# A change to a kernel

A Trainium2 kernel in raw Bass. Each change is traced through the code before it is run; then its result is given, and at the end why.

## The inputs

From the reference program:

~~~python
D_MODEL = 1024
BATCH = 1
SEQ = 256
DEPTH = 2
HEAD_DIM = 64
BRANCH_WIDTH = 512
N_BRANCH = 4
SSM_HEADS = 8
SSM_HEAD_DIM = 64
SSM_INNER = SSM_HEADS * SSM_HEAD_DIM
SSM_GROUPS = 2
SSM_STATE = 128
SSM_CONV = 4
SSM_CHUNK = 256
SSM_CONV_CH = SSM_INNER + 2 * SSM_GROUPS * SSM_STATE
FOX_HEADS = 8
MOBA_HEADS = 8
MOBA_BLOCK = 256
MOBA_TOPK = 3
MOBA_Q_BLOCK = 64
DSA_HEADS = 8
IDX_HEADS = 4
IDX_DIM = 64
DSA_TOPK = 256
Q_BLOCK = 128
ROPE_THETA = 10000.0
FFN_HIDDEN = -(-8 * D_MODEL // (3 * 256)) * 256
EPS = 1e-6
IN_SPLITS = (
    SSM_INNER, SSM_INNER, SSM_GROUPS * SSM_STATE, SSM_GROUPS * SSM_STATE, SSM_HEADS,
    FOX_HEADS * HEAD_DIM, FOX_HEADS * HEAD_DIM, FOX_HEADS * HEAD_DIM, FOX_HEADS,
    MOBA_HEADS * HEAD_DIM, MOBA_HEADS * HEAD_DIM, MOBA_HEADS * HEAD_DIM,
    DSA_HEADS * HEAD_DIM, DSA_HEADS * HEAD_DIM, DSA_HEADS * HEAD_DIM,
    IDX_HEADS * IDX_DIM, IDX_DIM, IDX_HEADS,
)
D_IN = sum(IN_SPLITS)
CTX_LEN = 256
GRID_W = 64
A_HEADS = 4
def setup_inputs(seed=0):
    out = dict(first_inputs(seed))
    for name, value in second_inputs(seed + 1).items():
        if name != "x":
            out[name + "_2"] = value
    return out
def setup_inputs(seed=0):
    import zlib
    import numpy as np
    out = dict(_drawn_inputs(seed))
    spreads = {}
    factors = {'b_gate': 4.639,
     'norm1_g_2': 3.804,
     'ln_v_g_2': 6.679,
     'ln_v_b_2': 8.0,
     'b_s_2': 8.0,
     'q_norm_g_2': 8.0,
     'k_norm_g_2': 8.0,
     'lam_q1_2': 3.173,
     'lam_k1_2': 197.168,
     'lam_q2_2': 6.094,
     'lam_k2_2': 189.168,
     'subln_g_2': 5.692,
     'conv_b_2': 8.0,
     'ln_c_g_2': 8.0,
     'ln_c_b_2': 37.693,
     'ffn_conv_b_2': 8.0,
     'norm2_g_2': 3.944}
    for name, (base, spread) in spreads.items():
        noise = np.random.default_rng([zlib.crc32(name.encode()), seed]).standard_normal(out[name].shape)
        drawn = base * np.exp(spread * noise) if base else spread * noise
        out[name] = jnp.asarray(drawn.astype(out[name].dtype))
    for name, factor in factors.items():
        out[name] = (out[name] * factor).astype(out[name].dtype)
    return out
~~~

## The kernel

This version passes the check below. Parts that the changes do not touch are left out, as marked.

~~~python
import math
from contextlib import ExitStack
import numpy as np
import concourse.bass as bass
from concourse import mybir
ALU = mybir.AluOpType
ACT = mybir.ActivationFunctionType
F32 = mybir.dt.float32
F32R = mybir.dt.float32r
AX_X = mybir.AxisListType.X
P = 128
D = 1024
KD = D // P
# ... lines 14 to 20 left out
BW = HEADS * HD
C_Z, C_XBC, C_DT = 0, 512, 1536
C_FOX, C_FF = 1544, 3080
C_MOBA, C_DSA = 3088, 4624
# ... lines 25 to 35 left out
C_Q, C_K, C_V, C_C = 512, 1024, 1536, 2048
# ... lines 37 to 42 left out
SLAB_K = 2
# ... lines 44 to 46 left out
class Step:
    def __init__(self, kind, n=None, gain=None, x=None, sums0=None, out0=None, used=None, src=None, col=None,
                 waits=None, dst=None, kt=None, bank=None, hi=None, blocks=None, s=None, weight=None, layer=None, row=None,
                 w=None, act=None, tiles=None, banks=None, first=None, last=None, c=None, a=None, evac=None, turned=None,
                 ready=None, l=None, bank_t=None, xs=None, h=None, q=None, sums=None, ybanks=None, heads=None, g=None, br=None,
                 j=None, vcol=None, qt=None, mix=None, x0=None, f=None, war=None, silu=None, mc=None, gate=None, i=None,
                 k=None, lo=None, halves=None, sq0=None, ssq0=None, t=None, k0=None, sq=None, n0=None, pool=False, split=None,
                 d=None, parts=None, rest=None, after=()):
        self.kind = kind
        self.n, self.gain, self.x, self.sums0, self.out0, self.used, self.src, self.col, self.waits = n, gain, x, sums0, out0, used, src, col, waits
        self.dst, self.kt, self.bank, self.hi, self.blocks, self.s, self.weight, self.layer, self.row = dst, kt, bank, hi, blocks, s, weight, layer, row
        self.w, self.act, self.tiles, self.banks, self.first, self.last, self.c, self.a, self.evac = w, act, tiles, banks, first, last, c, a, evac
        self.turned, self.ready, self.l, self.bank_t, self.xs, self.h, self.q, self.sums, self.ybanks = turned, ready, l, bank_t, xs, h, q, sums, ybanks
        self.heads, self.g, self.br, self.j, self.vcol, self.qt, self.mix, self.x0, self.f = heads, g, br, j, vcol, qt, mix, x0, f
        self.war, self.silu, self.mc, self.gate, self.i, self.k, self.lo, self.halves, self.sq0 = war, silu, mc, gate, i, k, lo, halves, sq0
        self.ssq0, self.t, self.k0, self.sq, self.n0, self.pool, self.split, self.d = ssq0, t, k0, sq, n0, pool, split, d
        self.parts, self.rest, self.rounds = parts, rest, []
        self.after = list(after)
class Planner:
    def __init__(self):
        self.steps = []
# ... lines 68 to 81 left out
    def misc(self):
        return self.bank(self.free[self.tick("free_turn") % len(self.free)])
# ... lines 84 to 94 left out
    def now(self, name):
        return self.count.get(name, 0)
    def add(self, kind, **k):
        st = Step(kind=kind, **k)
# ... lines 99 to 101 left out
    return Step(kind="warm", n=n, waits=[("psum_free7", pl.uses[7])])
def drained(*banks):
    return [(f"psum_free{b}", k + 1) for b, k in banks]
def interleave(a, b):
    out, i = [], 0
    for n, s in enumerate(a):
# ... lines 108 to 112 left out
def weave(slabs, others):
    out, i = [], 0
    for at, st in others:
        while i < min(at, len(slabs)):
            out.append(slabs[i])
            i += 1
        out.append(st)
    return out + slabs[i:]
def riding(slabs, att, splits):
    heads = [n for n, st in enumerate(att) if st.kind == "attn_v"]
    return (slabs[:1] + att[:1] + slabs[1:2] + interleave(slabs[2:-3], att[1:heads[-1]]) + slabs[-3:-2] + att[heads[-1]:]
            + slabs[-2:-1] + splits + slabs[-1:])
def gemm(pl, weight, layer, act, tiles, nk, col0, width, evac, row0=0, kt0=0, ready=(), turned=False, order=None, parts=None, early=0, late=0,
         **more):
    steps = []
    order = order or range(0, nk, SLAB_K)
    hasdict = isinstance(ready, dict)
    held = []
    for c, (a, w) in enumerate(widths(width)):
        banks = []
        for _ in range(w // P if turned else tiles):
            banks.append(pl.gemm_bank())
        for at, k in enumerate(order):
            n = min(SLAB_K, nk - k)
            last = at == len(order) - 1
            st = Step(kind="slab", s=len(pl.slabs), weight=weight, layer=layer, row=row0 + k, n=n, col=col0 + a, w=w,
                      act=act, kt=kt0 + k, tiles=tiles, banks=banks, first=at == 0, last=last, c=c, a=a, evac=evac,
                      turned=turned, **more)
            st.ready = []
            if c == 0 and hasdict:
                st.ready = [w for i in range(n) for w in ready.get(k + i, [])]
            elif c == 0 and at == 0:
                st.ready = list(ready)
            if c == 0 and at < early or a + w == width and at >= len(order) - late:
                st.parts = parts
                held.append(Step(kind="slab_rest", rest=st, banks=banks))
                if isinstance(ready, list) and c == 0:
                    st.ready, held[-1].ready = ([w for i in range(n) for w in half.get(k + i, [])] for half in ready)
            elif isinstance(ready, list) and c == 0 and early:
                st.ready = [w for half in ready for i in range(n) for w in half.get(k + i, [])]
            b, use = banks[-1 if turned or not st.parts else st.parts[-1][-1]]
# ... lines 154 to 158 left out
            if held and (last or c == 0 and at == early - 1):
# ... lines 160 to 167 left out
            elif (pl.mod_queue or pl.mod_last) and tiles == 2 and st.s >= 3 * RING_W:
                if pl.mod_queue and at % 4 == 0 and at + 3 < len(order):
                    st.after = mod_ride(pl, pl.next_bank())
                elif at % 4 == 2:
                    st.after = mod_reader(pl, pl.next_bank())
    return steps
MOD_COLS = list(range(0, 2 * KD)) + list(range(3 * KD, 5 * KD))
MOD_GATES = (list(range(2 * KD, 3 * KD)), list(range(5 * KD, 6 * KD)))
# ... lines 176 to 178 left out
    st = Step(kind="slab", s=len(pl.slabs), weight="w_mod_2", layer=l, c=c, evac="mod", mc=n, banks=[pl.bank(bank)],
              first=True, last=True, war=pl.mod_reads[n - 2] if n >= 2 else [])
    b, use = st.banks[0]
    st.used = (f"psum_full{b}", use + 1)
# ... lines 183 to 185 left out
def mod_reader(pl, bank):
    if not pl.mod_last:
        return []
    st = pl.mod_last.pop(0)
    l, c, part = st.layer, st.c, st.c // KD
    bk = pl.bank(bank)
    pl.mod_reads.append([(f"psum_full{bk[0]}", bk[1] + 1)])
    if part in (2, 5):
        return [Step(kind="mod_gate", l=l, c=c, mc=st.mc, gate=part // 3, j=c % KD, waits=drained(*st.banks), banks=[bk])]
    steps = [Step(kind="mod_cols", l=l, c=c, mc=st.mc, waits=drained(*st.banks), banks=[bk])]
    if part in (1, 4) and c % KD == KD - 1:
        steps.append(Step(kind="mod_gain", l=l, i=part // 3, waits=drained(bk)))
    return steps
def plan_first(pl):
    pl.mod_queue = [(i, c) for i in range(DEPTH) for c in MOD_COLS]
    for l in range(DEPTH):
        def split(src, col, waits, dst, kt, blocks=2):
            bk = pl.misc()
            return Step(kind="split", src=src, col=col, waits=list(waits), dst=dst, kt=kt, bank=bk,
                        hi=pl.tick("split_hi"), blocks=blocks)
        def split_ready(ss):
            return {s.kt + i: drained(s.bank) for s in ss for i in range(s.blocks)}
        def norm(g):
            n = pl.tick("norms")
            x0 = pl.now("x_new")
            if n > 1:
                pl.steps.append(warm(pl, 14))
            ss = [split("x", 256 * i, [("x_new", x0 - 2 + 2 * (i // 2))], "act", 2 * i) for i in range(4)]
            for st in ss:
                st.gain = g
            pl.steps += ss
            pl.add("norm", n=n, x=x0)
            return n, split_ready(ss)
        def postnorm(g, out):
            n = pl.now("postnorms")
# ... lines 221 to 223 left out
            st = pl.add("postnorm", n=n, gain=g, x0=pl.now("x_new"), mix=drained(*out[-1].banks))
            pl.tick("x_new", 4)
        nm, ready = norm(2 * l)
        u = gemm(pl, "w_in", l, "act", 2, KD, 0, D_IN, "u", ready=ready, i=nm)
        per = KD // SLAB_K
# ... lines 229 to 242 left out
        for h in range(HEADS + 1):
            at = 37 + (5 * h + 2) // 4
            if h:
                head = dict(l=l, h=h - 1, q=l * HEADS + h - 1, ybanks=ybanks)
                ssm.append((at + (1 if h < HEADS else 0), Step(kind="ssm_m", **head)))
                ssm.append((at + 2, Step(kind="ssm_b", **head)))
            if h < HEADS:
                ssm.append((at, Step(kind="ssm_a", l=l, h=h, q=l * HEADS + h, bank=pl.bank(4 + h % 2),
# ... lines 251 to 254 left out
        def attention(br, qcol, waits):
            banks = [pl.bank(b) for b in FREE_BANKS]
            steps = [Step(kind="qkT", l=l, br=br, col=qcol, banks=banks, waits=waits)]
            base = pl.now("heads")
# ... lines 259 to 270 left out
        def gates(n, j):
            g = pl.now("gates")
            pl.tick("gates")
            return gemm(pl, "w_gate", l, "act", 2, KD, n * D + j * NW, NW, "gate", g=g, br=n, j=j, i=nm,
                        war=[("merged", merged.get(g - 2, 0))])
        def proj(n, j, ready):
            g = base_gate + 2 * n + j
            ps = gemm(pl, "w_branch", l, "y%d" % (n % 2), 2, BW // P, j * NW, NW, "proj", row0=n * (BW // P),
                      ready=ready, g=g, br=n, j=j)
# ... lines 280 to 282 left out
        base_gate = pl.now("gates")
        fox, _ = attention("fox", C_FOX, u_upto(C_FOX + 2 * BW))
        fox_splits = branch_splits(1, head_out(fox))
        pl.steps += weave(u, ssm)
        given = drained(*[st.bank for st in ssm_splits])
        rope = [Step(kind="rope", n=3 * l + n, col=c, heads=h, waits=u_upto(D_IN) + given)
                for n, (c, h) in enumerate(((C_MOBA, 16), (C_DSA, 16), (C_IQ, 5)))]
# ... lines 290 to 300 left out
        moba, _ = attention("moba", C_MOBA, roped[:1])
        beside = []
        for st in moba:
            beside += [st] + ([keep.pop(0)] if st.kind == "attn_v" and keep else [])
        moba_splits = branch_splits(2, head_out(moba))
        dsa, _ = attention("dsa", C_DSA, roped[1:2])
        dsa_splits = branch_splits(3, head_out(dsa))
        y = [drained(*[s.bank for s in ss]) for ss in (ssm_splits, fox_splits, moba_splits, dsa_splits)]
        g = gates(0, 0)
        pl.steps += weave(g, [(2, Step(kind="ssm_norm", l=l))] + [(4, st) for st in ssm_splits + rope])
# ... lines 311 to 316 left out
        for st in pl.slabs[first:]:
            st.pool = st.evac != "mod" and st.s % 3 == 0
        half = proj(3, 0, y[3])
        ms = [split("scr", 256 * g, [("merged", pl.now("merged") + 2 * (g // 2))], "ym", 2 * g) for g in range(4)]
        pl.steps += half + weave(gates(3, 1), [(2, st) for st in ms[:2]]) + proj(3, 1, y[3])
        out = gemm(pl, "w_out", l, "ym", 2, KD, 0, D, "mix", ready=split_ready(ms))
        pl.steps += weave(out, [(2, st) for st in ms[2:]])
        postnorm(2 * l, out)
        nm, ready = norm(2 * l + 1)
        hidden, waiting, ups = [], [], {}
        pl.last_ffn, pl.x_ffn = len(pl.slabs), pl.now("x_new")
        for c, (a, w) in enumerate(widths(FFN)):
            f = pl.now("hidden")
            pl.tick("hidden")
            g = gemm(pl, "w_ffn_in", l, "act", 2, KD, a, w, "silu", ready=ready if c == 0 else (), f=f, i=nm,
                     war=drained(*ups[c - 2]) if c >= 2 else [])
            pl.steps += interleave(g, waiting)
            up = gemm(pl, "w_ffn_in", l, "act", 2, KD, FFN + a, w, "up", f=f, i=nm, silu=g[0].banks,
# ... lines 335 to 339 left out
                st = split("hb%d" % (f % 2), k, drained(*ups[c]), "hid", (a + k) // P, min(2, (w - k) // P))
                st.c = c
                waiting.append(st)
            hidden += waiting
        out = gemm(pl, "w_ffn_out", l, "hid", 2, KF, 0, D, "mix", ready=split_ready(hidden))
        pl.steps += weave(out, [(3, st) for st in waiting])
        pl.last_out = out
        postnorm(2 * l + 1, out)
def plan_second(pl):
    assert not pl.mod_queue and not pl.mod_last
    pl.mod_bank, pl.mod_gap, pl.turns = 7, 2, (0, 1, 2, 3)
    def ending(root, splits):
        two = pl.steps[-2:]
        del pl.steps[-2:]
        pl.steps += [root] + two[:1] + splits[:2] + two[1:]
        return Step(kind="res_rest", rest=two[1].rest)
    for l in range(DEPTH):
        T = 4 if l == 0 else 2
        pl.x_start[l] = pl.now("x_new")
        def norm(i, tiles, sums, first=False):
            n = pl.tick("roots2")
            root = Step(kind="norm2", n=n, tiles=tiles, x=pl.now("x_new"), sums=sums, first=first)
            out = pl.tick("xn_out", len(tiles))
            ss = [Step(kind="modsplit", l=l, i=i, k=k, tiles=tiles, bank=pl.misc(), waits=[("xn_out", out)], lo=pl.tick("mod_lo"),
                       q=pl.tick("mod_half"), last=k in (2, KD - 2)) for k in range(0, KD, 2)]
            return root, ss, {st.k + i: [("mod_lo", st.lo)] for st in ss for i in range(2)}
        def between(ss):
            return [(0, st) for st in ss[:4]] + [(1, st) for st in ss[4:6]] + [(2, st) for st in ss[6:]]
        lat, ctx = [0, 1], [2, 3]
        now = pl.now("norm2_sums")
        if l == 0:
            root, c, of_ctx = norm(0, ctx, pl.tick("norm2_sums", 4))
            for at, st in zip((9, 12, 13, 14, 15, 16), [Step(kind="ctx_sums", n=now), root] + c):
                at = pl.steps.index(pl.last_out[at])
                pl.steps[at:at] = [st]
            root, a, of_lat = norm(0, lat, pl.tick("norm2_sums", 4), first=True)
            ss = [(0, root), (3, a[0]), (3, a[1]), (4, a[2]), (4, a[3])]
            ready = [of_ctx, of_lat]
        else:
# ... lines 379 to 421 stand in the diff
        pl.tick("units", len(units))
        made = {}
        pl.turns = (0, 1)
        for i in range(len(units) + 3):
            behind = []
            for kind, u in (("att2_s", i), ("att2_v", i - 3), ("att2_t", i - 2), ("att2_e", i), ("att2_m", i - 1)):
                if not 0 <= u < len(units):
                    continue
                t, h = units[u]
                banks = {"att2_s": (4, 5) if u % 2 else (6, 7), "att2_m": (), "att2_e": (), "att2_t": (2,), "att2_v": (3,)}[kind]
                st = Step(kind=kind, l=l, t=t, h=h, q=base + u, k0=0 if t < 2 else 2, banks=[pl.bank(b) for b in banks])
                made[kind, u] = st
                if kind == "att2_e":
                    st.banks = made["att2_s", u].banks
                if kind == "att2_s":
                    st.waits = drained(*qkt.banks)
                elif kind == "att2_m":
                    st.waits = drained(*made["att2_s", u].banks)
                elif kind == "att2_v":
                    st.waits = drained(*made["att2_t", u].banks) + landed(gv)
                att.append(st)
                if kind == "att2_v":
                    behind += pending[:1]
                    del pending[:1]
                    if h == B_HEADS - 1:
                        subs.append(Step(kind="subln", l=l, t=t, n=pl.tick("subs"), waits=drained(st.banks[0])))
                        behind.append(subs[-1])
                        for part in ("subln_root", "subln_scale"):
                            pending.append(Step(kind=part, l=l, t=t, n=subs[-1].n))
            att += behind
        att += pending
        pl.mod_queue = [(l, c) for c in MOD_GATES[0]]
        stream = mod_ride(pl, pl.gemm_turn()) + mod_ride(pl, pl.gemm_turn())
        for i in range(2, KD + 2):
# ... lines 456 to 461 stand in the diff
            if i == 4:
                cback = Step(kind="cback", l=l, tiles=T, banks=[pl.gemm_bank() for i in range(T // 2)])
                cln = ln(C_C, 2, drained(*cback.banks))
                stream += [cback, cln[0]]
            if i == 6:
                stream += [cln[1], Step(kind="csilu", l=l, tiles=T, n=cln[0].n)]
        pl.steps += interleave(stream, att)
        pl.turns = (0, 1, 2, 3)
        order = [0, 1, 6, 7, 2, 3, 4, 5]
        cols = [0, P] + [C_Q + P * i for i in range(4)] + [C_C, C_C + P]
        done = {0: drained(*agate.banks), 6: [("csilu_out", l + 1)], 2: [("subln_out", subs[-1].n)]}
        ss = [Step(kind="ysplit", l=l, k=k, col=cols[k], tiles=T, bank=pl.misc(), waits=done.get(k, []),
                   hi=pl.tick("split2_hi")) for k in order]
        def residual(weight, act, nk, g, ready, summed, others=(), order=None):
            out = gemm(pl, weight, l, act, T, nk, 0, D, "res", ready=ready, g=g, order=order, parts=[lat, ctx],
                       late=3 if T == 4 else 0)
            for st in out:
                if st.last:
                    st.x0, st.sums, st.l = pl.now("x_new"), pl.now("norm2_sums"), summed
                    pl.tick("x_new", T)
                    if summed:
                        pl.tick("norm2_sums", T)
            pl.steps += weave(out, others)
        residual("w_out_2", "act2", KD, 0, {st.k: drained(st.bank) for st in ss}, True, between(ss), order[::SLAB_K])
        now = pl.now("norm2_sums")
        if T == 4:
            root, a, ready = norm(1, lat, now - 2)
            rest = ending(root, a)
            root, b, of_ctx = norm(1, ctx, now)
            ready = [ready, of_ctx]
            ss = [(0, rest), (1, a[2]), (1, a[3]), (2, root), (3, b[0]), (3, b[1]), (4, b[2]), (4, b[3])]
        else:
            hot = warm(pl, 24)
            root, a, ready = norm(1, lat, now)
            pl.steps += [root, hot]
            ss = [(0, a[0]), (0, a[1]), (1, a[2]), (1, a[3])]
        pl.mod_queue, pl.mod_every, pl.mod_since = [(l, c) for c in MOD_GATES[1]], 5, 0
        base = pl.now("hid_lo")
        pl.turns, pl.gemm_banks = tuple(range(7)), 0
        for c, (a, w) in enumerate(widths(FFN)):
            n0 = pl.now("hid_lo")
            for weight, evac in (("w_gate_2", "ffg"), ("w_val_2", "ffv")):
                pl.steps += weave(gemm(pl, weight, l, "act2", T, KD, a, w, evac, ready=ready, turned=True, n0=n0,
                                       parts=[lat, ctx], early=4 if T == 4 and c == 0 and weight == "w_gate_2" else 0), ss)
                ready = ss = ()
            pl.tick("hid_lo", w // P)
        assert not pl.mod_queue and not pl.mod_last
        pl.mod_every = 0
        pl.turns = (0, 1, 2, 3)
# ... lines 511 to 517 left out
def build(nc, A, out, second=True):
    pl = Planner()
# ... lines 520 to 522 left out
    pl.steps = [one for st in pl.steps for one in [st] + st.after]
    slabs, dense = pl.slabs, pl.dense
    for st in dense:
        name = "slab_split_pool" if st.pool else "slab_split"
        st.split = (name, pl.tick(name))
    used, waiting = -1, []
    for st in pl.steps:
        if st.kind == "slab":
            waiting.append(st.s + AHEAD)
        if st.kind in ("slab", "slab_rest"):
            while waiting and (waiting[0] >= len(slabs) or slabs[waiting[0]].evac == "mod" or slabs[waiting[0]].d - RING_S <= used):
                st.rounds.append(waiting.pop(0))
            of = st.rest or st
            if of.evac != "mod" and (st.rest or not st.parts):
                used = of.d
    with ExitStack() as ctx:
        def sb(name, shape, dt=F32, stack=ctx):
            return stack.enter_context(nc.sbuf_tensor(name, shape, dt))
        sems = {}
        def sem(name):
            if name not in sems:
                sems[name] = ctx.enter_context(nc.semaphore(name))
# ... lines 545 to 557 left out
        wraw = sb("wraw", [P, RING_W, SLAB_K, NW])
        whi = sb("whi", [P, RING_S, SLAB_K, NW], F32R)
        wlo = sb("wlo", [P, RING_S, SLAB_K, NW], F32R)
# ... lines 561 to 570 left out
        stream = sb("stream", [P, 2])
        cond = sb("cond", [P, KD, 2])
        condm = sb("condm", [P, KD, 32])
# ... lines 574 to 579 left out
        modT = sb("modT", [P, DEPTH, MODS * KD, 2])
        modg = sb("modg", [P, DEPTH, 2, KD, 2])
# ... lines 582 to 585 left out
        at_offset("pad_common", ctx)
        psum = ctx.enter_context(nc.psum_tensor("psum", [P, 8, 512], F32))
        one = ctx.enter_context(ExitStack())
# ... lines 589 to 593 left out
        act_h = sb("act_h", [P, KD, SEQ], F32R, one)
        act_l = sb("act_l", [P, KD, SEQ], F32R, one)
        y_h = sb("y_h", [P, KD, SEQ], F32R, one)
        y_l = sb("y_l", [P, KD, SEQ], F32R, one)
# ... lines 598 to 603 left out
        ngain = sb("ngain", [P, DEPTH * 2, KD], F32, one)
# ... lines 605 to 671 left out
        two = ctx.enter_context(ExitStack())
# ... lines 673 to 676 left out
        act2_h = sb("act2_h", [P, KD, 4 * P], F32R, two)
        act2_l = sb("act2_l", [P, KD, 4 * P], F32R, two)
# ... lines 679 to 736 left out
        block = ctx.enter_context(nc.Block())
        GAINS = ["norm_mix_post", "norm_ffn_post"]
        @block.sync
        def _(sp):
# ... lines 741 to 743 left out
            def load_parameters():
                o = P
                for t, n, parts in ((tri, P, P), (ones, P, P), (cmask, 3 * P, P), (smask, 3 * P, P), (cossin, 128, P),
                                    (negsel, 16, 16), (cossin2, 128, P), (stream, 2, P)):
                    dst = t[0:parts]
# ... lines 749 to 752 left out
                    sp.dma_start(dst, A["consts"][0:parts, o:o + n]).then_inc(sem("consts_landed"), 16)
# ... lines 754 to 760 left out
            order = {id(st): n for n, st in enumerate(pl.steps)}
# ... lines 762 to 812 left out
            sp.wait_ge(sem("x_new"), pl.now("x_new"))
# ... lines 814 to 816 left out
        def _(pool):
# ... lines 818 to 823 left out
            def rstds(out, ssq, width, ready):
                done(pool.tensor_scalar(out, ssq, 1.0 / width, EPS, ALU.mult, ALU.add))
                pool.tensor_tensor(out, out, minus_half[:, 0:out.shape[1]], ALU.pow).then_inc(sem(ready), 1)
# ... lines 827 to 829 left out
            for st in pl.steps:
# ... lines 831 to 850 left out
                if st.kind == "qk_sums":
                    for t in range(st.tiles):
                        pool.wait_ge(sem("qk_ssq"), st.sq0 + t + 1)
# ... lines 854 to 900 left out
        def _(act):
# ... lines 902 to 919 left out
            for st in pl.steps:
# ... lines 921 to 927 left out
                if st.kind == "slab" and st.parts and st.evac != "res":
                    continue
                if st.kind == "slab_rest" and st.rest.evac != "res":
                    st = st.rest
                if st.kind == "slab":
# ... lines 933 to 966 left out
                    if st.evac == "ffg":
                        for j, bk in enumerate(st.banks):
# ... lines 969 to 971 left out
                    if st.evac == "ffv":
                        for j, bk in enumerate(st.banks):
                            need(act, drained(bk))
                            nc.scalar.activation(hid2_h[:, st.col // P + j, 0:st.tiles * P], ft[:, j, 0:st.tiles * P],
                                                 ACT.Copy).then_inc(sem("hid_hi"), 1)
                    if st.evac == "res" and st.l:
                        residual_squares(st, st.parts[0] if st.parts else range(st.tiles))
                if st.kind == "res_rest" and st.rest.l:
                    residual_squares(st.rest, st.rest.parts[1])
                if st.kind == "cond":
                    act.wait_ge(sem("cond_zero"), 1)
                    act.wait_ge(sem("params_landed"), 16 * PARAMS)
                    nc.scalar.activation(condm[:, :, 0:2], cond[:, :, :], ACT.Silu).then_inc(sem("cond_silu"), 1)
                if st.kind == "ctx_sums":
                    act.wait_ge(sem("ctx_landed"), 16)
                    for i, (t, c) in enumerate(((2, 0), (2, 1), (3, 0), (3, 1))):
                        need(act, [("norm2_sums", st.n + i)])
                        nc.scalar.activation(junk[:, :], x[:, t, c * NW:(c + 1) * NW], ACT.Square,
                                             accum_out=sums4[:, t, c:c + 1]).then_inc(sem("norm2_sums"), 1)
                if st.kind == "norm2" and st.first:
                    for i, (t, c) in enumerate(((0, 0), (1, 0), (0, 1), (1, 1))):
                        need(act, [("x_new", st.x + i - 3), ("norm2_sums", st.sums + i - 4)])
                        nc.scalar.activation(junk[:, :], x[:, t, c * NW:(c + 1) * NW], ACT.Square,
                                             accum_out=sums4[:, t, c:c + 1]).then_inc(sem("norm2_sums"), 1)
                if st.kind == "modsplit":
                    m, h = turned_rows(st)
                    act.wait_ge(sem("mod_ready"), 2 * st.l + st.i + 1)
                    act.wait_ge(sem("mod_half"), st.q)
                    need(act, [("mod_lo", st.lo - 2)])
                    i, k = st.tiles[0] // 2, st.k + 1
                    nc.scalar.activation(m[:, 1, :], psum[:, st.bank[0], SEQ:2 * SEQ], ACT.Identity,
                                         scale=modg[:, st.l, st.i, k, i:i + 1], bias=modT[:, st.l, 24 * st.i + k, i:i + 1]
                                         ).then_inc(sem("mod_own"), 1)
                    act.wait_ge(sem("mod_own"), st.q)
                    nc.scalar.activation(h(act2_h), m, ACT.Copy).then_inc(free(st.bank), 1)
                if st.kind == "ysplit":
                    filled(act, st.bank)
                    n = st.tiles * P
                    nc.scalar.activation(act2_h[:, st.k, 0:n], psum[:, st.bank[0], 0:n], ACT.Copy
                                         ).then_inc(sem("split2_hi"), 1)
                if st.kind == "qk_sums":
                    need(act, st.waits)
                    for t in range(st.tiles):
# ... lines 1015 to 1021 stand in the diff
                    for i in range(0, 8, 2):
                        bk, n = st.banks[i], (4 if i >= 4 else st.tiles) * P
                        filled(act, bk)
                        nc.scalar.activation((kT if i >= 4 else qT)[:, i % 4, 0:n], psum[:, bk[0], 0:n], ACT.Copy
                                             ).then_inc(free(bk), 1)
                if st.kind == "att2_e":
                    n = (4 - st.k0) * P
                    act.wait_ge(sem("att2_max"), st.q + 1)
                    for m in range(2):
                        nc.scalar.activation(e2[:, st.q % 2, m, 0:n], psum[:, st.banks[m][0], 0:n], ACT.Exp,
                                             scale=B_QK ** -0.5, bias=nm2[:, st.q % 4, m:m + 1],
                                             accum_out=rs2[:, st.q % 4, m:m + 1]).then_inc(free(st.banks[m]), 1)
                if st.kind == "att2_t":
                    n = (4 - st.k0) * P
                    filled(act, st.banks[0])
                    nc.scalar.activation(aT[:, st.q % 2, 0:n], psum[:, st.banks[0][0], 0:n], ACT.Copy
                                         ).then_inc(free(st.banks[0]), 1)
                if st.kind == "subln":
                    act.wait_ge(sem("sub_bounded"), st.n)
                    for h in range(B_HEADS):
                        nc.scalar.activation(sqb[:, h * B_V:(h + 1) * B_V],
                                             p[:, st.t, C_Q + h * B_V:C_Q + (h + 1) * B_V], ACT.Square,
                                             scale=2.0 ** -SUB_EXP, accum_out=ssq_b[:, 4 * st.t + h:4 * st.t + h + 1]
                                             ).then_inc(sem("sub_sq"), 1)
                if st.kind == "cglu":
                    need(act, st.waits)
                    v = p[:, 0:st.tiles, C_C + C_W:]
                    nc.scalar.activation(v, v, ACT.Sigmoid).then_inc(sem("c_open"), 1)
                if st.kind == "cT":
                    n = st.tiles * P
                    for b, bk in enumerate(st.banks):
                        filled(act, bk)
                        nc.scalar.activation(cin[:, b, 0:n], psum[:, bk[0], 0:n], ACT.Copy).then_inc(free(bk), 1)
                if st.kind == "c_taps_slow":
                    need(act, drained(*st.banks))
                    for k in st.n:
                        if k == PADC:
                            continue
# ... lines 1060 to 1074 left out
                if st.kind == "gelu":
# ... lines 1076 to 1093 left out
                if st.kind == "conv":
                    for i, bk in enumerate(st.banks):
# ... lines 1096 to 1115 left out
                if st.kind == "cb":
                    for g, bk in enumerate(st.banks):
# ... lines 1118 to 1130 left out
                if st.kind == "qkT":
                    for i, bk in enumerate(st.banks):
                        filled(act, bk)
                        nc.scalar.activation(qkT[:, 2 * i:2 * i + 2, :], bank3(bk), ACT.Copy).then_inc(free(bk), 1)
                if st.kind == "attn_e":
                    act.wait_ge(sem("attn_max"), st.q + 1)
                    i, r = st.q % 3, st.q % 4
                    for t, (a, b) in enumerate(((0, P), (P, 3 * P))):
# ... lines 1139 to 1144 left out
                if st.kind == "idxT":
                    for i, bk in enumerate(st.banks):
# ... lines 1147 to 1149 left out
                if st.kind == "idx":
# ... lines 1151 to 1153 left out
                    for i, bk in enumerate(st.banks):
# ... lines 1155 to 1158 left out
        def _(dve):
# ... lines 1160 to 1188 left out
            for st in pl.steps:
# ... lines 1190 to 1197 left out
                if st.kind == "slab" and st.parts and st.evac != "res":
                    continue
                if st.kind == "slab_rest" and st.rest.evac != "res":
                    st = st.rest
                if st.kind == "slab":
# ... lines 1203 to 1241 left out
                    if st.evac == "res":
                        residual_sum(st, st.parts[0] if st.parts else range(st.tiles))
                    if st.evac == "ffg":
                        need(dve, [("hid_lo", st.n0)])
                        for j, bk in enumerate(st.banks):
# ... lines 1247 to 1273 left out
                                      ALU.add).then_inc(free(st.banks[0]), 1)
                if st.kind == "mod_gate":
                    dve.wait_ge(sem("gates_landed"), 16 * 4 * (st.l + 1))
                    bk = st.banks[0]
                    filled(dve, bk)
                    g = gates2[:, st.gate, :, st.j * P:(st.j + 1) * P]
                    dve.tensor_tensor(g, g, psum[:, bk[0], 0:2 * P].rearrange("p (i n) -> p i n", i=2), ALU.add
                                      ).then_inc(free(bk), 1)
                if st.kind == "mod_gain":
                    need(dve, st.waits)
                    i = st.i
                    dve.scalar_tensor_tensor(modg[:, st.l, i], modT[:, st.l, 24 * i + KD:24 * i + 2 * KD, :], 1.0,
                                             ng(st.l)[:, i, :].unsqueeze(2).to_broadcast([P, KD, 2]), ALU.add, ALU.mult
                                             ).then_inc(sem("mod_ready"), 1)
                if st.kind == "res_rest":
                    residual_sum(st.rest, st.rest.parts[1])
                if st.kind == "norm2":
                    dve.wait_ge(sem("ctx_landed"), 16)
                    dve.wait_ge(sem("rstd2_ready"), st.n)
                    for t in st.tiles:
                        dve.tensor_scalar(diag[:, t, :], ident[:, :], rstd4[:, t:t + 1], None, ALU.mult
                                          ).then_inc(sem("xn_out"), 1)
                if st.kind == "modsplit":
                    m, h = turned_rows(st)
                    i = st.tiles[0] // 2
                    dve.wait_ge(sem("mod_ready"), 2 * st.l + st.i + 1)
                    filled(dve, st.bank)
                    need(dve, [("mod_lo", st.lo - 2)])
                    dve.tensor_scalar(m[:, 0, :], psum[:, st.bank[0], 0:SEQ], modg[:, st.l, st.i, st.k, i:i + 1],
                                      modT[:, st.l, 24 * st.i + st.k, i:i + 1], ALU.mult, ALU.add).then_inc(sem("mod_half"), 1)
                    if held_rows:
                        lower_rows(held_rows)
                    held_rows = st
                    if st.last:
                        lower_rows(st)
                        held_rows = None
                if st.kind == "ysplit":
                    n = st.tiles * P
                    dve.wait_ge(sem("split2_hi"), st.hi)
# ... lines 1313 to 1319 stand in the diff
                        dve.tensor_reduce(lam[:, 0:2], lamp[:, :, :], AX_X, ALU.add).then_inc(sem("lam_sums"), 1)
                    for t in range(st.tiles):
                        dve.wait_ge(sem("qk_sq"), st.sq0 + t + 1)
# ... lines 1323 to 1329 stand in the diff
                    settle()
                    step(dve.tensor_scalar(lam[:, 3:4], lam[:, 2:3], LAM_INIT[st.l], -1.0, ALU.add, ALU.mult))
                if st.kind == "qk_scale":
                    need(dve, st.waits)
                    dve.wait_ge(sem("qk_rstd"), st.sq0 + st.t + 1)
                    t, i = st.t, st.i
                    half = p[:, t, C_Q + i * 512:C_Q + (i + 1) * 512]
                    v = half.rearrange("p (g d) -> p g d", d=B_QK)
                    step(dve.tensor_tensor(v, v, ssq[:, t * 16 + i * 8:t * 16 + i * 8 + 8].unsqueeze(2).to_broadcast(
                        [P, 8, B_QK]), ALU.mult))
                    settle()
                    ins = dve.tensor_tensor(v, v, qkg[:, i, :].unsqueeze(1).to_broadcast([P, 8, B_QK]), ALU.mult)
                    if t < 2:
                        step(ins)
                        v = half.rearrange("p (g a i d) -> p g a i d", g=8, a=2, i=2)
                        lo, up = v[:, :, :, 0, :], v[:, :, :, 1, :]
                        c, s = (cossin2[:, t, j].unsqueeze(1).to_broadcast([P, 8, 2, 16]) for j in range(2))
                        r = [spin[:, j * 256:(j + 1) * 256].rearrange("p (g a d) -> p g a d", g=8, a=2) for j in range(3)]
                        settle()
                        step(dve.tensor_tensor(r[0], lo, c, ALU.mult))
                        step(dve.tensor_tensor(r[1], up, s, ALU.mult))
                        step(dve.tensor_tensor(r[2], lo, s, ALU.mult))
                        settle()
                        step(dve.tensor_tensor(lo, r[0], r[1], ALU.subtract))
                        settle()
                        step(dve.tensor_tensor(r[0], up, c, ALU.mult))
                        settle()
                        ins = dve.tensor_tensor(up, r[0], r[2], ALU.add)
                    ins.then_inc(sem("qk_normed"), 1)
                if st.kind == "qkT2":
                    for i in range(1, 8, 2):
                        bk, n = st.banks[i], (4 if i >= 4 else st.tiles) * P
                        filled(dve, bk)
                        dve.tensor_copy((kT if i >= 4 else qT)[:, i % 4, 0:n], psum[:, bk[0], 0:n]).then_inc(free(bk), 1)
                if st.kind == "att2_s":
                    n = (4 - st.k0) * P
                    nm = nm2[:, st.q % 4, :]
                    for m in range(2):
                        filled(dve, st.banks[m])
# ... lines 1369 to 1380 left out
                if st.kind == "att2_v":
                    filled(dve, st.banks[0])
                    dve.tensor_scalar(p[:, st.t, C_Q + st.h * B_V:C_Q + (st.h + 1) * B_V], psum[:, st.banks[0][0], 0:B_V],
                                      ri2[:, st.q % 4, 0:1], None, ALU.mult).then_inc(free(st.banks[0]), 1)
                if st.kind == "subln":
                    need(dve, st.waits)
                    v = p[:, st.t, C_Q:C_K]
# ... lines 1388 to 1396 left out
                if st.kind == "subln_scale":
# ... lines 1398 to 1402 left out
                    for h in range(B_HEADS):
                        v = p[:, t, C_Q + h * B_V:C_Q + (h + 1) * B_V]
# ... lines 1405 to 1409 left out
                if st.kind == "cglu":
# ... lines 1411 to 1427 left out
                if st.kind == "cback":
                    for i, bk in enumerate(st.banks):
# ... lines 1430 to 1432 left out
                if st.kind == "ln":
                    T = st.tiles
                    v = p[:, 0:T, st.col:st.col + A_W]
                    need(dve, st.waits)
                    step(dve.tensor_reduce(lnm[:, 0:T], v, AX_X, ALU.add))
                    settle()
                    step(dve.tensor_scalar(lnm[:, 0:T], lnm[:, 0:T], -1.0 / A_W, None, ALU.mult))
                    settle()
                    dve.tensor_tensor(v, v, lnm[:, 0:T].unsqueeze(2).to_broadcast([P, T, A_W]), ALU.add
                                      ).then_inc(sem("ln_centred"), 1)
                if st.kind == "ln_scale":
                    T = st.tiles
                    v = p[:, 0:T, st.col:st.col + A_W]
                    dve.wait_ge(sem("ln_rstd"), st.n)
                    for t in range(T):
                        step(dve.scalar_tensor_tensor(v[:, t], v[:, t], lns[:, t:t + 1], lnrow(st.g), ALU.mult, ALU.mult))
                    settle()
                    dve.tensor_tensor(v, v, lnrow(st.g + 1).unsqueeze(1).to_broadcast([P, T, A_W]), ALU.add
                                      ).then_inc(sem("ln_out"), 1)
                if st.kind == "agate":
                    for i, bk in enumerate(st.banks):
# ... lines 1454 to 1540 left out
                if st.kind == "cb":
                    for t, bk in enumerate(st.xs):
# ... lines 1543 to 1565 left out
                if st.kind == "ssm_y":
                    for t, bk in enumerate(st.ybanks):
# ... lines 1568 to 1571 left out
                    for t, bk in enumerate(st.ybanks):
# ... lines 1573 to 1658 left out
        def _(pe):
# ... lines 1660 to 1663 left out
            def products(st, part):
                i = st.d % RING_S
                for t in range(st.tiles) if part is None else st.parts[part]:
# ... lines 1667 to 1680 left out
            def turned_products(st, part):
                i = st.d % RING_S
                tiles = range(st.tiles) if part is None else st.parts[part]
                cols = slice(tiles[0] * P, (tiles[-1] + 1) * P)
                for j, bk in enumerate(st.banks):
# ... lines 1686 to 1698 left out
            for st in pl.steps:
                if st is conv_first:
                    pe.wait_ge(sem("consts_landed"), 16 * CONSTS)
                if st.kind == "slab" and st.evac == "mod":
# ... lines 1703 to 1707 left out
                    for k in range(KD):
# ... lines 1709 to 1711 left out
                elif st.kind == "slab":
                    need(pe, st.ready)
                    need(pe, [st.split])
                    (turned_products if st.turned else products)(st, 0 if st.parts else None)
                elif st.kind == "slab_rest":
                    need(pe, st.ready or [])
                    (turned_products if st.rest.turned else products)(st.rest, 1)
# ... lines 1719 to 1722 left out
                if st.kind == "mod_cols":
                    need(pe, st.waits)
                    fill(pe, st.banks[0])
                    dot(psum[:, st.banks[0][0], 0:2], modrow[:, st.mc % 2, :], stream[:, :]).then_inc(full(st.banks[0]), 1)
                if st.kind == "mod_gate":
# ... lines 1728 to 1730 left out
                    for i in range(2):
                        ins = dot(psum[:, bk[0], i * P:(i + 1) * P], stream[:, i:i + 1].to_broadcast([P, P]),
# ... lines 1733 to 1748 left out
                if st.kind == "qkT2":
                    pe.wait_ge(sem("qk_normed"), st.sq0)
                    for i, bk in enumerate(st.banks):
                        fill(pe, bk)
                        for t in range(4 if i >= 4 else st.tiles):
                            ins = turn(psum[:, bk[0], t * P:(t + 1) * P], p[:, t, C_Q + i * P:C_Q + (i + 1) * P])
                        ins.then_inc(full(bk), 1)
                if st.kind == "att2_s":
                    need(pe, st.waits)
                    for m, bk in enumerate(st.banks):
# ... lines 1759 to 1776 left out
                if st.kind == "cT":
                    pe.wait_ge(sem("c_glu"), st.l + 1)
                    for b, bk in enumerate(st.banks):
# ... lines 1780 to 1784 left out
                if st.kind == "cback":
                    pe.wait_ge(sem("c_conv"), st.l + 1)
                    pe.wait_ge(sem("c_added"), (C_CONV - 1) * (st.l + 1))
                    for i, bk in enumerate(st.banks):
# ... lines 1789 to 1794 left out
                if st.kind == "agate":
                    pe.wait_ge(sem("ln_out"), st.n)
                    for i, bk in enumerate(st.banks):
# ... lines 1798 to 1810 left out
                if st.kind in ("conv", "qkT"):
                    col = C_XBC if st.kind == "conv" else st.col
                    need(pe, st.waits)
                    for i, bk in enumerate(st.banks):
# ... lines 1815 to 1833 left out
                if st.kind == "cb":
                    pe.wait_ge(sem("conv_silu"), 3 * st.l + 2)
                    for g, bk in enumerate(st.banks):
# ... lines 1837 to 1839 left out
                    for t, bk in enumerate(st.xs):
# ... lines 1841 to 1865 left out
                if st.kind == "attn_s":
# ... lines 1867 to 1871 left out
                    for t, (c, n) in enumerate(((0, P), (P, SEQ))):
# ... lines 1873 to 1892 left out
                if st.kind == "idxT":
                    need(pe, st.waits)
                    pe.wait_ge(sem("idx_key"), st.l + 1)
                    for i, bk in enumerate(st.banks):
# ... lines 1897 to 1902 left out
                if st.kind == "idx":
                    need(pe, st.waits)
                    n = P * (st.qt + 1)
                    for i, bk in enumerate(st.banks):
# ... lines 1907 to 1912 left out
def constants():
# ... lines 1914 to 1916 left out
    later = np.where(upto.T > 0, 0.0, NEG)
# ... lines 1918 to 1931 left out
    return np.concatenate([eye, upto, np.ones((P, P)), later, zero, later, later.T, zero, later.T, cs, neg, cs2, rows],
                          1).astype(np.float32)
def prepare(inputs):
# ... lines 1935 to 1940 left out
    A["pre_gains"] = pre.reshape(2 * DEPTH, KD, P).transpose(2, 0, 1)
# ... lines 1942 to 1945 left out
    A["w_mod_pieces"] = f["w_mod_2"].reshape(DEPTH, KD, P, MODS * KD, P).transpose(0, 3, 2, 1, 4).reshape(
        DEPTH, MODS * KD, P, KD * P)
    A["cond_cols"] = np.stack([f["c_2"].reshape(KD, P).T, f["c_ctx_2"].reshape(KD, P).T], 2)
# ... lines 1949 to 1951 left out
    norms = np.stack([f["norm1_g_2"], f["norm2_g_2"]], 1).reshape(DEPTH, 2, KD, P).transpose(0, 3, 1, 2)
# ... lines 1953 to 1970 left out
~~~

## The check

Each version is built for the chip and then run in the instruction-level simulator with its race detector on. The run must end, and the outputs must be finite and agree with the reference within bounds. A version can fail by a data race, a semaphore race, a deadlock, NaN or inf, wrong values, a read of memory that it has not written, or a refusal by the build. The simulator fills memory that was never written with NaN and refuses most reads of bytes that still belong to an earlier tile.

## Change 1, to the kernel above

~~~diff
--- before.py
+++ after.py
@@ -379,43 +379,45 @@
             root, a, ready = norm(0, lat, now - 2)
             rest = ending(root, a)
             root, b, of_ctx = norm(0, ctx, now)
-            ss = [(1, a[2]), (1, a[3]), (1, rest), (2, root), (4, b[0]), (4, b[1]), (5, b[2]), (5, b[3])]
+            ss = [(0, rest), (1, a[2]), (1, a[3]), (2, root), (3, b[0]), (3, b[1]), (4, b[2]), (4, b[3])]
+            ready = [ready, of_ctx]
         pl.first_slab[l] = len(pl.slabs)
         def project(col, tiles, ready=(), **more):
             return gemm(pl, "w_in_2", l, "act2", tiles, KD, col, NW, "p", ready=ready, **more)
         def landed(*products):
             return drained(*[b for g in products for b in g[-1].banks])
-        gq = project(C_Q, T, ready, parts=[ctx, lat], early=4 if l == 0 else 0)
+        gk = project(C_K, 4, ready, parts=[lat, ctx] if l else [ctx, lat], early=4)
+        gq = project(C_Q, T)
         gc = project(C_C, T)
-        gk = project(C_K, 4, of_ctx if l else ())
-        moved = len(gq) - KD // SLAB_K
+        moved = len(gk) - KD // SLAB_K
         ga = project(0, T)
         gv = project(C_V, 4)
         cglu = Step(kind="cglu", l=l, tiles=T, waits=landed(gc))
+        qkt = Step(kind="qkT2", l=l, tiles=T, sq0=pl.now("qk_sq") + T + 4, banks=[pl.misc() for _ in range(8)])
         ct = Step(kind="cT", l=l, tiles=T, banks=[pl.misc(), pl.misc()])
         taps = [PADC] + [k for k in range(C_CONV) if k != PADC]
         wide = [Step(kind="c_taps", l=l, tiles=T, banks=ct.banks, n=taps[i:i + 4], last=i + 4 >= C_CONV)
                 for i in range(0, C_CONV, 4)]
         slow = [Step(kind="c_taps_slow", l=l, tiles=T, banks=ct.banks, n=taps[i:i + 3]) for i in range(0, C_CONV, 3)]
         qk = []
-        for i, (g, tiles, at) in enumerate(((gq, T, 4), (gk, 4, 12))):
+        for i, g, tiles, at in ((1, gk, 4, 4), (0, gq, T, 8)):
             more = dict(l=l, i=i, tiles=tiles, waits=landed(g), sq0=pl.now("qk_sq"))
             pl.tick("qk_sq", tiles)
             qk.append((at, Step(kind="qk_sums", **more)))
             qk += [(at + 1 + min(t, 2), Step(kind="qk_scale", t=t, **more)) for t in range(tiles)]
-        qkt = Step(kind="qkT2", l=l, tiles=T, sq0=pl.now("qk_sq"), banks=[pl.misc() for _ in range(8)])
         gelu = Step(kind="gelu", l=l, tiles=T, waits=landed(ga))
         def ln(col, g, waits):
             n = pl.tick("lns")
             more = dict(l=l, tiles=T, col=col, g=g, n=n, sq=pl.tick("ln_sq", T), waits=waits)
             return Step(kind="ln", **more), Step(kind="ln_scale", **more)
         aln = ln(A_W, 0, [("gelu_out", l + 1)])
-        others = [(8, cglu), (9, ct)] + list(zip((9, 10, 11, 12, 16, 17, 18, 19), wide))
-        others += [(10 + n, st) for n, st in enumerate(slow)]
-        others += qk + [(16, qkt), (16, gelu), (18, aln[0]), (19, aln[1])]
+        others = qk + [(12, qkt), (12, cglu), (13, ct)] + list(zip((13, 14, 15, 16, 17, 18, 19, 19), wide))
+        late = slow[7:] if l == 0 else []
+        others += [(14 + (n if l == 0 else n // 2), st) for n, st in enumerate(slow) if st not in late]
+        others += [(16, gelu), (18, aln[0]), (19, aln[1])]
         others = ss + [(at + moved, st) for at, st in others]
         others.sort(key=lambda v: v[0])
-        pl.steps += weave(gq + gc + gk + ga + gv, others)
+        pl.steps += weave(gk + gq + gc + ga + gv, others)
         att, subs, pending = [], [], []
         units = [(t, h) for t in range(T) for h in range(B_HEADS)]
         base = pl.now("units")
@@ -456,6 +458,8 @@
             stream += mod_reader(pl, pl.gemm_turn())
             if i < KD:
                 stream += mod_ride(pl, pl.gemm_turn())
+            stream += late[:2]
+            del late[:2]
             if i == 2:
                 agate = Step(kind="agate", l=l, tiles=T, n=aln[0].n, banks=[pl.gemm_bank(), pl.gemm_bank()])
                 stream.append(agate)
@@ -1015,7 +1019,7 @@
                         need(act, [("qk_ssq", st.sq0 + max(0, t - 1))])
                         a = C_Q + st.i * 512
                         nc.scalar.activation(sq[:, t % 2, 0:512], p[:, t, a:a + 512], ACT.Square).then_inc(sem("qk_sq"), 1)
-                    if st.i == 0:
+                    if st.i:
                         act.wait_ge(sem("lam_sums"), st.l + 1)
                         nc.scalar.activation(lam[:, 0:2], lam[:, 0:2], ACT.Exp).then_inc(sem("lam_exp"), 1)
                 if st.kind == "qkT2":
@@ -1313,7 +1317,7 @@
                     dve.tensor_tensor(act2_l[:, st.k, 0:n], psum[:, st.bank[0], 0:n], act2_h[:, st.k, 0:n].bitcast(F32),
                                       ALU.subtract).then_inc(free(st.bank), 1)
                 if st.kind == "qk_sums":
-                    if st.i == 0:
+                    if st.i:
                         dve.wait_ge(sem("rows2_landed"), 16 * 2 * (st.l + 1))
                         step(dve.tensor_tensor(lamp[:, :, :], lamv[:, :, 0, :], lamv[:, :, 1, :], ALU.mult))
                         settle()
@@ -1323,7 +1327,7 @@
                         dve.tensor_reduce(ssq[:, t * 16 + st.i * 8:t * 16 + st.i * 8 + 8],
                                           sq[:, t % 2, 0:512].rearrange("p (g d) -> p g d", d=B_QK), AX_X, ALU.add
                                           ).then_inc(sem("qk_ssq"), 1)
-                    if st.i == 0:
+                    if st.i:
                         continue
                     dve.wait_ge(sem("lam_exp"), st.l + 1)
                     step(dve.tensor_tensor(lam[:, 2:3], lam[:, 0:1], lam[:, 1:2], ALU.subtract))
~~~

### Trace

1. The diff, hunk by hunk.
 - Layer 1 `ss` is reordered to `(0, rest) ... (4, b[3])`, and `ready` becomes a list of two dicts.
 - `gk` becomes the first projection, with `parts` and `early=4` in both layers. `gq` loses its `ready`, and `moved` comes from `gk`.
 - `qkt` takes its eight `misc` banks before `ct`, with `sq0` computed ahead of the ticks.
 - The qk loop runs k first, at 4, then q, at 8. `cglu`, `ct`, `wide` and `slow` get later places.
 - `late = slow[7:]` in layer 0 moves into the attention `stream`.
 - Three `st.i == 0` tests become `st.i` (`lam_sums`, `lam_exp`, buffers `lam`, `lamp`).

2. Layer 1 readiness. `gemm` with a list sets, for `at < early`, `st.ready, held[-1].ready` from the two halves in list order. Layer 1 has `ready = [lat dict, of_ctx]` with `parts=[lat, ctx]`; layer 0 has `[of_ctx, of_lat]` with `[ctx, lat]`. Both match. The width is NW, a single column chunk, so four slabs are followed by four `slab_rest` steps: `len(gk)` is 8 and `moved` is 4 in both layers.

3. Can a slab wait for a modsplit listed behind it? Layer 1 runs: rest, slab 0, a2, a3, slab 1, root, slab 2, b0, b1, slab 3, b2, b3, then the rest steps. Slabs 0 and 1 need k 0..3, which are a0 and a1, placed by `ending` before the last residual step. `st.last` at k=2 flushes both held lowers. Slabs 2 and 3 need a2 and a3, flushed at k=6, and both stand before slab 1. The rest steps need b0..b3, all listed earlier. No wait points forward. The residual into `w_gate_2` in layer 0 uses the same list, and its arithmetic agrees.

4. Does `gq` without `ready` read `act2` too early? TensorE runs matmuls in program order, as the Trainium skill's TensorE page states, and the eight `gk` steps have waited for every `mod_lo` of both halves. `gq`, `gc`, `ga` and `gv` come after them on that queue. Closed.

5. PSUM use counts. Gemm banks are allocated gk, gq, gc, ga, gv, and `weave(gk + gq + gc + ga + gv, ...)` emits the same order. `misc` goes to the modsplits first, then 8 for `qkt`, then 2 for `ct`. The steps stand at most at 4 for modsplits, at 16 for `qkt` and at 17 for `ct` (12 and 13 plus 4). Allocation and emission agree, so no bank use number is overtaken. The first residual part's banks are drained before `gk` slab 0 can fill them; the second part's drain is `res_rest` at 0, ahead of the `gk` rest steps that fill tiles 2 and 3.

6. Evacuation of a split `gk`. ScalarE and VectorE skip a slab with `parts` and handle it at `slab_rest` through `st.rest`. The last rest step is index 7. `landed(gk)` uses `g[-1].banks`, and the held step carries `banks=banks`. `qk_sums` for k is at 4 + 4 = 8, so it follows index 7. `gq` occupies 8..11 and its `qk_sums` is at 12. `gc` occupies 12..15 and `cglu` is at 16. `ga` occupies 16..19 and `gelu` is at 20. Each consumer follows its producer.

7. Counters. Layer 0 has T=4. With start value 0, k has `sq0=0` and ticks 4, q has `sq0=4` and ticks 4, and `qkt.sq0 = 0 + 4 + 4 = 8`. Each of the eight `qk_scale` steps adds one to `qk_normed`, so `qkT2` waits for 8. In layer 1, T=2: start 8, k uses 8..11, q uses 12..13, and `qkt.sq0 = 14`, with six more increments. The numbers meet. The last `qk_scale` is at 11, before 12, where `qkT2` stands.

8. The ring `sq[:, t % 2]`. For q's first tile ScalarE needs `qk_ssq >= sq0`, which is all four k reductions. For t=2 it needs `sq0 + 1`, which is the reduction of t=0. No slot is overwritten before its read. `ssq` columns `t*16 + i*8` are disjoint for k and q, and `qk_scale` waits `qk_rstd >= sq0 + t + 1` with values issued in the new order.

9. The lambda chain. In the first step (i=1) VectorE forms `lamp`, reduces into `lam[:, 0:2]` and raises `lam_sums`; ScalarE squares its tiles, then waits `lam_sums >= l + 1` and raises `lam_exp`. VectorE raises `lam_sums` before waiting for `qk_sq`, so there is no cycle. `if st.i: continue` ends that step; the i=0 step then waits `lam_exp` and forms `lam[:, 3:4]`. All three tests were flipped together. Had one stayed, the first step would have waited for an Exp not yet listed; that does not occur.

10. The convolution taps. `wide` steps of four have places 13,14,15,16,17,18,19,19. The old zip also had eight places, so truncation does not change. `ct` at 13 precedes the first `wide` at 13 by list order under a stable sort. The first `slow` at 14 waits `drained(*st.banks)`, after `ct`.

11. Are the late taps issued before `cback`? PADC is skipped, and `cback` needs `c_added >= (C_CONV - 1) * (l + 1)`. Eight places of four cover at most 32 taps, hence at most 11 slow steps, and `slow[7:]` holds at most four. They are taken two at i=2 and two at i=3. `cback` is appended at i=4. `interleave` keeps the order of `stream`, and every compute engine walks the same list, so `cback` cannot hold back the taps it needs. In layer 1 `late` is empty and places `14 + n // 2` run to 19. No tap is lost or doubled.

12. Do late taps share scratch with attention? `cin` is written by `cT` from both banks, and the next write in printed lines is in layer 1, after `cback` of layer 0 has waited for every add. The product buffers of `c_taps_slow` are in left-out lines, so an alias with attention scratch cannot be read off.

13. Split ring. The rounds in `build` advance `used` only at the rest step, so four held slabs need room in RING_S. A residual with `late=3` followed by `early=4` already occurs in layer 0 before `w_gate_2`; layer 1 repeats the same order of slabs and rests, and the generic `rounds` computation covers it.

14. No operand changes shape, engine or memory, and no tensor is added. The riskiest new access is the late `c_taps_slow` work beside attention; `stream` order and the `c_added` wait at `cback` order its result. The second is the early `act2` read in layer 1, closed by the two-half `ready`. The forecast is that the check is met, with remaining doubt in the unseen scratch buffers.

Verdict before the run: it passes the check (chance of passing: 83 in 100).

### Result

The version passed the check.

## Why change 1 passed

A near version deadlocked:

~~~text
DeadlockException: Deadlock detected!
simulate(): machine quiescent with 23 timeline(s) still parked — deadlock:
  core 0 I-1805: parked on SemWait { wait: SyncWait { sync_type: semaphore, id: 141, ant_name: Some("qk_ssq"), wait_mode: sem_ge_imm, wait_value: Some(1), wait_reg: None }, receive_overhead_ns: 35 }
  core 0 I-18197: parked on SemWait { wait: SyncWait { sync_type: semaphore, id: 108, ant_name: Some("slab_split"), wait_mode: sem_ge_imm, wait_value: Some(344), wait_reg: None }, receive_overhead_ns: 12 }
[cut]
~~~

From that version to this one:

~~~diff
--- before.py
+++ after.py
@@ -418,5 +418,5 @@
         others = ss + [(at + moved, st) for at, st in others]
         others.sort(key=lambda v: v[0])
-        pl.steps += weave(gq + gq + gc + ga + gv, others)
+        pl.steps += weave(gk + gq + gc + ga + gv, others)
         att, subs, pending = [], [], []
         units = [(t, h) for t in range(T) for h in range(B_HEADS)]
~~~

The change moves the K projection first: `gk` takes `ready`, and the first `qk_sums` step waits `landed(g)` for `gk`. It could most easily have broken in the emission order, because a Step that `gemm` returns issues no product until it stands in `pl.steps`. The line that keeps it right is `weave(gk + gq + gc + ga + gv, others)`: each planned projection is emitted once, in allocation order, ahead of its consumers.

The near version has `gq + gq + gc`, so `gk` is never emitted and `gq` runs twice. Nothing then fills the banks behind `landed(gk)`, the K squares do not start, and `qk_ssq` never reaches 1. The message shows a wait on `qk_ssq` for 1. It is likely Pool's first `st.sq0 + t + 1`, since ScalarE's own wait for 1 (t = 2) stands behind `need(act, st.waits)`, which cannot be met without `gk`. The wait on `slab_split` for 344 is likely TensorE's `need(pe, [st.split])`, starved because the missing slabs still hold numbers in the slab and split counts; the listing is cut and does not name the pairs. The rule, that each planned producer must be issued exactly once before its waits, comes from the code; the message shows what its breach does.

On a chip. No chip run of this version is shown, and a pass in the simulator leaves that open.

The trace in hindsight. The forecast was right. Steps 5 and 6 decided it: allocation order against the `weave` line, then each consumer's place after its producer. One false aside, in step 9: "Had one stayed, the first step would have waited for an Exp not yet listed". If only the last VectorE test had stayed, the i=1 step would wait `lam_exp`, which ScalarE raises in that same step. If either other test had stayed, no first-step wait on the Exp arises. The finding did not use this. The other recounted numbers hold: 8 `gk` steps, `qkt.sq0` 8 then 14, places 8, 12, 16, 20. Step 11's bound assumes `C_CONV`, left out, fits eight `wide` places; steps 12 and 13 rested on left-out lines. The pass settles their doubts for the simulator only.

To carry over. When a change reorders planned projections, check that the emitted concatenation holds every planned group exactly once, in bank-allocation order, and that each consumer's place counts all the steps of the group it waits for.
